# A change to a kernel

A Trainium2 kernel in Tile. Each change is traced through the code before it is run; then its result is given, and at the end why.

## The inputs

From the reference program:

~~~python
D_MODEL = 1024
BATCH = 1
SEQ = 1024
DEPTH = 1
HEAD_DIM = 64
W_FOX = (D_MODEL * 3 // 8) // HEAD_DIM * HEAD_DIM
N_HEADS_FOX = W_FOX // HEAD_DIM
CONV_CH = D_MODEL // 4
W_DIL = D_MODEL - W_FOX - CONV_CH
N_HEADS_DIL = W_DIL // HEAD_DIM
DILATION_PAIRS = ((128, 1), (512, 4), (2048, 16))
CONV_K = 31
FFN_CONV_K = 3
D_FF = ((8 * D_MODEL // 3 + 127) // 128) * 128
Q_BLOCK = 128
EPS = 1e-6
OFF_QA = 0
OFF_KA = OFF_QA + W_FOX
OFF_VA = OFF_KA + W_FOX
OFF_FA = OFF_VA + W_FOX
OFF_QB = OFF_FA + N_HEADS_FOX
OFF_KB = OFF_QB + W_DIL
OFF_VB = OFF_KB + W_DIL
OFF_GV = OFF_VB + W_DIL
OFF_GG = OFF_GV + CONV_CH
N_IN = OFF_GG + CONV_CH
kernel_name = 'hybrid_fox_dilated_conformer_convffn'
_first_inputs = setup_inputs
_narrow_inputs = setup_inputs
~~~

The reference program's inputs, by name, type and shape:

~~~text
x: float32 [1, 1024, 1024]
ln1_g: float32 [1, 1024]
w_in: float32 [1, 1024, 2822]
b_forget: float32 [1, 6]
g_out_fox: float32 [1, 384]
g_out_dil: float32 [1, 384]
conv_w: float32 [1, 31, 256]
conv_b: float32 [1, 256]
cnorm_g: float32 [1, 256]
cnorm_b: float32 [1, 256]
w_o: float32 [1, 1024, 1024]
ln2_g: float32 [1, 1024]
w_up: float32 [1, 1024, 5632]
ffn_conv_w: float32 [1, 3, 5632]
ffn_conv_b: float32 [1, 5632]
w_down: float32 [1, 2816, 1024]
g_final: float32 [1024]
~~~

## The kernel

This version passes the check below.

~~~python
from contextlib import ExitStack, nullcontext
import concourse.bass as bass
import concourse.tile as tile
from concourse import mybir
from concourse._compat import with_exitstack
F32 = mybir.dt.float32
F32R = mybir.dt.float32r
BF16 = mybir.dt.bfloat16
AF = mybir.ActivationFunctionType
ALU = mybir.AluOpType
PSUM = bass.MemoryType.PSUM
P = 128
S = 1024
D = 1024
DT = D // P
NT = S // P
HALF = 512
NFOX = 6
NPAIR = 3
DFF = 2816
NFF = DFF // P
EPS = 1e-6
W0, W1, W2, W3 = 1.0, 0.4, 1.4, 2.0
BIG = 1e30
NOUT1 = 8
N2 = 0
FE = (0, 6, 5, 4)
ORD = (1, 6, 7, 5, 4, 2, 3)
PARTS = ((0, 1, 2), (3, 4, 5), (6, 7, 8))
NPR = 9
LAST = 2 * NPR
NL = NFF - LAST
C_LN1, C_LN2, C_GF, C_GFOX, C_GDIL = 0, 8, 16, 24, 27
C_CB, C_CNG, C_CNB, C_CW = 30, 32, 34, 36
C_FW = C_CW + 62
C_FB = C_FW + 3 * 44
C_BF = C_FB + 44
N_PAR = C_BF + NFOX
@with_exitstack
def hybrid_trunk(ctx: ExitStack, tc: tile.TileContext, xT, par, win, wvf, wo, wup, wdn,
                 tri, ident, dtab, outT):
    nc = tc.nc
    V, A, G, T = nc.vector, nc.scalar, nc.gpsimd, nc.tensor
    cp = ctx.enter_context(tc.tile_pool(name="cp", bufs=1))
    wp = ctx.enter_context(tc.tile_pool(name="wp", bufs=4))
    ap_ = ctx.enter_context(tc.tile_pool(name="ap", bufs=16))
    dram = ctx.enter_context(tc.tile_pool(name="dram", bufs=1, space=bass.MemoryType.DRAM))
    A.preload_act_table_set("natural_log_exp_and_others")
    prm = cp.tile([P, N_PAR], F32, name="prm")
    g1c = cp.tile([P, DT], F32, name="g1c")
    A.dma_start(g1c, par[:, C_LN1:C_LN1 + DT])
    A.dma_start(prm, par)
    idf = cp.tile([P, P], F32, name="idf")
    A.dma_start(idf, ident)
    trf = cp.tile([P, P], F32, name="trf")
    A.dma_start(trf, tri)
    idb = cp.tile([P, P], BF16, name="idb")
    mkb = cp.tile([P, P], BF16, name="mkb")
    onf = cp.tile([P, P], F32, name="onf")
    V.memset(onf, 1.0)
    epst = cp.tile([P, 1], F32, name="epst")
    V.memset(epst, EPS)
    def ln_exp_set():
        tc.keep_in_program_order(A.preload_act_table_set("natural_log_exp_and_others"))
    def col(c):
        return prm[:, c:c + 1]
    def act_tile(name, dt=F32R):
        return ap_.tile([P, S], dt, tag="act", name=name, bufs=16)
    def pair_tile(name, shape=None, dt=F32R):
        return ap_.tile(shape or [P, S], dt, tag="pair", name=name, bufs=8)
    def load_w(src, kt, name, hi_eng=None, lo_eng=None):
        with tc.high_priority():
            raw = wp.tile([P, 4, P], F32, tag="raw", name=f"raw_{name}", bufs=2)
            nc.sync.dma_start(raw[:, 0:kt, :], src)
            hi = wp.tile([P, 4, P], F32R, tag="wh", name=f"wh_{name}", bufs=3)
            lo = wp.tile([P, 4, P], F32R, tag="wl", name=f"wl_{name}", bufs=3)
            if hi_eng is G:
                G.tensor_scalar(hi[:, 0:kt], raw[:, 0:kt], 1.0, 0.0, op0=ALU.mult, op1=ALU.add)
            elif hi_eng is V:
                V.tensor_copy(hi[:, 0:kt], raw[:, 0:kt])
            else:
                A.copy(hi[:, 0:kt], raw[:, 0:kt])
            (lo_eng or G).tensor_sub(lo[:, 0:kt], raw[:, 0:kt], hi[:, 0:kt].bitcast(F32))
        return [(hi[:, j, :], lo[:, j, :]) for j in range(kt)]
    def load_chunk(src, kt, name, **kw):
        w = []
        for k0 in range(0, kt, 4):
            n = min(4, kt - k0)
            w += load_w(src[:, k0:k0 + n, :], n, f"{name}_{k0}", **kw)
        return w
    def mm3(ps, w, x, sl, first, last):
        wh, wl = w
        xh, xl = x
        T.matmul(ps, lhsT=wh, rhs=xh[:, sl], start=first, stop=False)
        T.matmul(ps, lhsT=wh, rhs=xl[:, sl], start=False, stop=False)
        T.matmul(ps, lhsT=wl, rhs=xh[:, sl], start=False, stop=last)
    def mm_gen(ps, ws, xs, sl):
        n = len(ws)
        for i in range(n):
            mm3(ps, ws[i], xs[i], sl, i == 0, i == n - 1)
            yield
    def drain(gen):
        for _ in gen:
            pass
    def mm_all(ps, ws, xs, sl):
        drain(mm_gen(ps, ws, xs, sl))
    def colsum(ps, *srcs):
        for n, o in enumerate(srcs):
            T.matmul(ps, lhsT=onf, rhs=o, start=n == 0, stop=n == len(srcs) - 1)
    def rsqrt(out, ps, n_mean, v, t):
        V.tensor_scalar(v, ps, 1.0 / n_mean, EPS, op0=ALU.mult, op1=ALU.add)
        A.activation(t, v, AF.Ln)
        A.activation(out, t, AF.Exp, scale=-0.5)
        V.tensor_mul(t, out, out)
        V.tensor_mul(t, t, v)
        V.tensor_scalar(t, t, -0.5, 1.5, op0=ALU.mult, op1=ALU.add)
        V.tensor_mul(out, out, t)
    HS = [slice(0, HALF), slice(HALF, S)]
    with ExitStack() as cb_:
        bp = cb_.enter_context(tc.tile_pool(name="bp", bufs=1))
        ps1 = cb_.enter_context(tc.tile_pool(name="ps1", bufs=2, space=PSUM))
        def sp_tile(name, shape=None, dt=F32):
            return bp.tile(shape or [P, S], dt, tag="sp", name=name, bufs=4)
        def y_tile(name):
            return bp.tile([P, S], F32, tag="y", name=name, bufs=4)
        def mm_ps(name, n=HALF):
            return ps1.tile([P, HALF], F32, tag="mm", name=name, bufs=2)
        def s_ps(name):
            return ps1.tile([P, HALF], F32, tag="s", name=name, bufs=3)
        def pt_ps(name):
            return ps1.tile([P, HALF], F32, tag="pt", name=name, bufs=2)
        def half_rsqrt(out, ps, n_mean, name):
            v = bp.tile([P, HALF], F32, tag="ph", name=f"{name}v", bufs=2)
            t = bp.tile([P, HALF], F32, tag="pl", name=f"{name}t", bufs=2)
            rsqrt(out, ps, n_mean, v, t)
        w_first = [load_chunk(win[c], 8, f"w{c}", hi_eng=G if c == 12 else None) if False else None
                   for c in ()]
        order = (12, 14, 13, 15)
        xs = []
        acc = bp.tile([P, S], F32, tag="cbA", name="xacc", bufs=1)
        wq = [[], []]
        gps = [[mm_ps("gv0a"), mm_ps("gv0b")], [s_ps("gg0a"), s_ps("gg0b")]]
        sq = None
        for k in range(DT):
            xr = sp_tile(f"xr{k}")
            xh, xl = act_tile(f"xh{k}"), act_tile(f"xl{k}")
            parts = HS if k == 0 else [slice(0, S)]
            for n, sl in enumerate(parts):
                with tc.high_priority():
                    nc.sync.dma_start(xr[:, sl], xT[k][:, sl])
                if k in (0, 4):
                    for c in range(2) if k else (n,):
                        wq[c] += load_w(win[order[c]][:, k:k + 4, :], 4, f"w{order[c]}_{k}", hi_eng=G if k else V)
            for sl in parts:
                A.activation(xh[:, sl], xr[:, sl], AF.Identity, scale=g1c[:, k:k + 1])
                V.scalar_tensor_tensor(xl[:, sl], xr[:, sl], g1c[:, k:k + 1], xh[:, sl].bitcast(F32),
                                       op0=ALU.mult, op1=ALU.subtract)
            xs.append((xh, xl))
            for c in range(2):
                for i in range(2):
                    mm3(gps[c][i], wq[c][k], xs[k], HS[i], k == 0, k == DT - 1)
            if k == 0:
                A.activation(acc, xr, AF.Square)
            else:
                if k % 2 == 1:
                    sq = bp.tile([P, 2, S], F32, tag="VS", name=f"sq{k}", bufs=3)
                A.activation(sq[:, k % 2], xr, AF.Square)
                V.tensor_add(acc, acc, sq[:, k % 2])
        r1b = cp.tile([P, S], F32, tag="rb", name="r1b", bufs=1)
        for i in range(2):
            ps = pt_ps(f"r1ps{i}")
            colsum(ps, acc[:, HS[i]])
            half_rsqrt(r1b[:, HS[i]], ps, D, f"r1{i}")
        V.tensor_copy(idb, idf)
        V.tensor_scalar(mkb, trf, -BIG, BIG, op0=ALU.mult, op1=ALU.add)
        r1c = cp.tile([P, NT], F32, name="r1c")
        rps = pt_ps("r1cps")
        for t in range(NT):
            T.transpose(rps[:, 32 * t:32 * t + 32], r1b[0:32, P * t:P * t + P], idf[0:32, 0:32])
        V.tensor_copy(r1c, rps[:, 0:32 * NT].rearrange("p (t c) -> p t c", c=32)[:, :, 0])
        us = [y_tile(f"gv{c}") for c in range(2)]
        gsg = [y_tile(f"gg{c}") for c in range(2)]
        for i in range(2):
            A.copy(us[0][:, HS[i]], gps[0][i])
            V.tensor_copy(gsg[0][:, HS[i]], gps[1][i])
        V.tensor_mul(us[0], us[0], r1b)
        V.tensor_mul(gsg[0], gsg[0], r1b)
        yc = [bp.tile([P, S], F32, tag=f"yc{c}", name=f"yc{c}") for c in range(2)]
        def gates1():
            for dst, wi in ((us[1], 13), (gsg[1], 15)):
                w = load_chunk(win[wi], 8, f"w{wi}")
                for i in range(2):
                    ps = mm_ps(f"g{wi}_{i}")
                    mm_all(ps, w, xs, HS[i])
                    V.tensor_mul(dst[:, HS[i]], ps, r1b[:, HS[i]])
        def gate_mul(c):
            A.activation(gsg[c], gsg[c], AF.Sigmoid)
            ln_exp_set()
            V.tensor_mul(us[c], us[c], gsg[c])
        wv = []
        for g in range(4):
            raw = sp_tile(f"wvr{g}", [P, 2, 390])
            nc.sync.dma_start(raw, wvf[g])
            hi = pair_tile(f"wvh{g}", [P, 2, 390])
            lo = pair_tile(f"wvl{g}", [P, 2, 390])
            A.copy(hi, raw)
            (G if g % 2 else V).tensor_sub(lo, raw, hi.bitcast(F32))
            wv += [(hi[:, j, :], lo[:, j, :]) for j in range(2)]
        fg = cp.tile([P, NT, NFOX], F32, name="fg")
        VS = [bp.tile([P, NT, 4, 64], F32R, tag="VS", name=f"VS{p}", bufs=3) for p in range(NPAIR)]
        for t in range(NT):
            ps = mm_ps(f"vps{t}")
            sl = slice(P * t, P * t + P)
            for k in range(DT):
                (wh, wl), (xh, xl) = wv[k], xs[k]
                T.matmul(ps[:, 0:390], lhsT=xh[:, sl], rhs=wh, start=k == 0, stop=False)
                T.matmul(ps[:, 0:390], lhsT=xh[:, sl], rhs=wl, start=False, stop=False)
                T.matmul(ps[:, 0:390], lhsT=xl[:, sl], rhs=wh, start=False, stop=k == DT - 1)
            vf = bp.tile([P, 390], F32, tag="ev", name=f"vf{t}", bufs=2)
            A.activation(vf, ps[:, 0:390], AF.Identity, scale=r1c[:, t:t + 1])
            for p in range(NPAIR):
                src = vf[:, P * p:P * p + P].rearrange("p (h d) -> p h d", d=64)
                A.copy(VS[p][:, t, 0::3, :], src)
                G.tensor_sub(VS[p][:, t, 1:3, :], src, VS[p][:, t, 0::3, :].bitcast(F32))
            G.tensor_add(fg[:, t, :], vf[:, 384:390], prm[:, C_BF:C_BF + NFOX])
        def proj_q(pr, out):
            QA, QB = pair_tile(f"QA{pr}"), pair_tile(f"QB{pr}")
            out["Q"] = (QA, QB)
            w = load_chunk(win[pr if pr < 3 else pr + 3], 8, f"wq{pr}")
            for i in range(2):
                ps = mm_ps(f"qps{pr}_{i}")
                yield from mm_gen(ps, w, xs, HS[i])
                qs = bp.tile([P, HALF], F32, tag="ev", name=f"qs{pr}_{i}", bufs=2)
                V.scalar_tensor_tensor(qs, ps, -0.125, r1b[:, HS[i]], op0=ALU.mult, op1=ALU.mult)
                h = HS[i]
                A.copy(QA[0:64, h], qs[0:64])
                A.copy(QB[64:128, h], qs[64:128])
                G.tensor_sub(QA[64:128, h], qs[0:64], QA[0:64, h].bitcast(F32))
                G.tensor_sub(QB[0:64, h], qs[64:128], QB[64:128, h].bitcast(F32))
        def proj_k(pr, out):
            KA = pair_tile(f"KA{pr}")
            if pr in (2, 4):
                kk = bp.tile([P, 2, S], F32R, tag="VS", name=f"KBL{pr}", bufs=3)
                KB, KL = kk[:, 0, :], kk[:, 1, :]
            else:
                KB, KL = pair_tile(f"KB{pr}"), pair_tile(f"KL{pr}")
            out["K"], out["KL"] = (KA, KB), KL
            w = load_chunk(win[pr + 3 if pr < 3 else pr + 6], 8, f"wk{pr}")
            for i in range(2):
                ps = mm_ps(f"kps{pr}_{i}")
                for n, _ in enumerate(mm_gen(ps, w, xs, HS[i])):
                    yield
                    if i == 0 and n == 3:
                        out.pop("late", lambda: None)()
                ks = bp.tile([P, HALF], F32, tag="ev", name=f"ks{pr}_{i}", bufs=2)
                V.tensor_mul(ks, ps, r1b[:, HS[i]])
                h = HS[i]
                A.copy(KA[0:64, h], ks[0:64])
                A.copy(KB[64:128, h], ks[64:128])
                G.tensor_scalar(KA[64:128, h], ks[0:64], 1.0, 0.0, op0=ALU.mult, op1=ALU.add)
                G.tensor_scalar(KB[0:64, h], ks[64:128], 1.0, 0.0, op0=ALU.mult, op1=ALU.add)
                V.tensor_sub(KL[0:64, h], ks[0:64], KA[0:64, h].bitcast(F32))
                V.tensor_sub(KL[64:128, h], ks[64:128], KB[64:128, h].bitcast(F32))
        def proj_v(pr, out):
            VSp = bp.tile([P, NT, 4, 64], F32R, tag="VS", name=f"VS{pr}", bufs=3)
            out["V"] = VSp
            w = load_chunk(win[13 + pr], 8, f"wv{pr}")
            vss = []
            def turn_v(i, vs):
                tp = pt_ps(f"vtp{pr}_{i}")
                for j in range(4):
                    T.transpose(tp[:, P * j:P * j + P], vs[:, P * j:P * j + P], idf)
                src = tp.rearrange("p (t h d) -> p t h d", t=4, d=64)
                hi = VSp[:, 4 * i:4 * i + 4, 0::3, :]
                A.copy(hi, src)
                V.tensor_sub(VSp[:, 4 * i:4 * i + 4, 1:3, :], src, hi.bitcast(F32))
            for i in range(2):
                ps = mm_ps(f"vtps{pr}_{i}")
                yield from mm_gen(ps, w, xs, HS[i])
                vs = bp.tile([P, HALF], F32, tag="ev", name=f"vs{pr}_{i}", bufs=2)
                V.tensor_mul(vs, ps, r1b[:, HS[i]])
                if i == 1:
                    turn_v(0, vss[0])
                vss.append(vs)
            out["late"] = lambda: turn_v(1, vss[1])
        def proj(pr, out):
            yield from proj_q(pr, out)
            if pr >= 3:
                yield from proj_v(pr, out)
            else:
                out["V"] = VS[pr]
            yield from proj_k(pr, out)
        def attention(pr, a, bias, fox, y):
            Q, K, KL, VSp = a["Q"], a["K"], a["KL"], a["V"]
            steps = [(i, h) for i in range(NT // 2) for h in range(2)]
            ws = {}
            def scores(n):
                i, h = steps[n]
                ro = slice(64 * h, 64 * h + 64)
                nm = f"{pr}_{i}_{h}"
                ws[n] = []
                for j in range(2):
                    qi = 2 * i + j
                    nk = P * (qi + 1)
                    qsl = slice(P * qi, nk)
                    w = sp_tile(f"w{nm}_{j}")
                    mn = None
                    for c0 in range(0, nk, HALF):
                        m = min(HALF, nk - c0)
                        ks = slice(c0, c0 + m)
                        ps = s_ps(f"s{nm}_{j}_{c0}")
                        diag = fox and c0 + m == nk
                        T.matmul(ps[:, 0:m], lhsT=Q[h][:, qsl], rhs=K[h][:, ks], start=True, stop=False)
                        T.matmul(ps[:, 0:m], lhsT=Q[h][ro, qsl], rhs=KL[ro, ks], start=False, stop=not diag)
                        if diag:
                            T.matmul(ps[:, m - P:m], lhsT=mkb, rhs=idb, start=False, stop=True)
                        m2 = bp.tile([P, 1], F32, tag="mn", name=f"mn{nm}_{j}_{c0}", bufs=8)
                        b = bias[h][:, ks] if fox else bias[h][:, S - nk + c0:S - nk + c0 + m]
                        V.tensor_tensor_reduce(out=w[:, ks], in0=ps[:, 0:m], in1=b, scale=1.0,
                                               scalar=3.0e38 if mn is None else mn,
                                               op0=ALU.add, op1=ALU.min, accum_out=m2)
                        mn = m2
                    den = bp.tile([P, 1], F32, tag="den", name=f"den{nm}_{j}", bufs=4)
                    A.activation(w[:, 0:nk], w[:, 0:nk], AF.Exp, scale=-1.0, bias=mn, accum_out=den)
                    rd = bp.tile([P, 1], F32, tag="rd", name=f"rd{nm}_{j}", bufs=4)
                    V.reciprocal(rd, den)
                    G.tensor_scalar(w[:, 0:nk], w[:, 0:nk], rd, 1.0, op0=ALU.mult, op1=ALU.mult)
                    ws[n].append(w)
                    yield W0 if n < 2 else W1
            def turn(n, m):
                i, h = steps[n]
                nm = f"{pr}_{i}_{h}_{m}"
                blocks = [(2 * m, 0), (2 * m, 1), (2 * m + 1, 0), (2 * m + 1, 1)]
                if m == i:
                    blocks.pop(2)
                pt = pt_ps(f"pt{nm}")
                for b, (kt, j) in enumerate(blocks):
                    T.transpose(pt[:, P * b:P * b + P], ws[n][j][:, P * kt:P * kt + P], idf)
                w = P * len(blocks)
                ph = bp.tile([P, HALF], F32R, tag="ph", name=f"ph{nm}", bufs=2)
                pl = bp.tile([P, HALF], F32R, tag="pl", name=f"pl{nm}", bufs=2)
                A.copy(ph[:, 0:w], pt[:, 0:w])
                V.tensor_sub(pl[:, 0:w], pt[:, 0:w], ph[:, 0:w].bitcast(F32))
                return ph, pl
            def values(n, m, av, phl):
                i, h = steps[n]
                for kk in range(2):
                    kt = 2 * m + kk
                    vt = VSp[:, kt, 2 * h:2 * h + 2, :].rearrange("p f d -> p (f d)")
                    full = m < i or kk == 0
                    o = av[:, 0:256] if full else av[:, P:256]
                    r = slice(256 * kk, 256 * kk + 256 if full else 384)
                    T.matmul(o, lhsT=vt, rhs=phl[0][:, r], start=kt == 0, stop=False)
                    T.matmul(o, lhsT=vt, rhs=phl[1][:, r], start=False, stop=kt == 2 * i + 1)
            yield from scores(0)
            yield from scores(1)
            for n, (i, h) in enumerate(steps):
                ro = slice(64 * h, 64 * h + 64)
                rx = slice(64 - 64 * h, 128 - 64 * h)
                av = ps1.tile([P, 256], F32, tag="av", name=f"av{pr}_{i}_{h}", bufs=1)
                prev = None
                for m in range(i + 1):
                    cur = turn(n, m)
                    yield W2 if n + 2 < len(steps) else W3
                    if prev is not None:
                        values(n, m - 1, av, prev)
                    prev = cur
                if n + 2 < len(steps):
                    yield from scores(n + 2)
                values(n, i, av, prev)
                tmp = bp.tile([P, 256], F32, tag="yt", name=f"yt{pr}_{i}_{h}", bufs=1)
                A.copy(tmp[ro], av[rx])
                V.tensor_add(y[ro, 256 * i:256 * i + 256], av[ro], tmp[ro])
        def mix(main, fill, units):
            due = 0.0
            for weight in main:
                due += weight * units / (4 * W0 + 12 * W1 + 12 * W2 + 8 * W3)
                while due >= 1:
                    due -= 1
                    next(fill, None)
        at = {pr: {} for pr in range(6)}
        def small(name):
            return cp.tile([P, NT * NFOX], F32, name=name)
        fgv = fg.rearrange("p t h -> p (t h)")
        ab, z, t2, pl_ = small("lf_a"), small("lf_z"), small("lf_t"), small("lf_p")
        V.tensor_scalar(ab, fgv, -1.0, None, op0=ALU.mult)
        V.tensor_tensor(ab, ab, fgv, op=ALU.min)
        A.activation(z, ab, AF.Exp)
        V.tensor_scalar(t2, z, 2.0, None, op0=ALU.add)
        V.reciprocal(t2, t2)
        V.tensor_mul(z, z, t2)
        V.tensor_mul(t2, z, z)
        V.tensor_scalar(pl_, t2, 1.0 / 17, None, op0=ALU.mult)
        for n in (15, 13, 11, 9, 7, 5, 3):
            V.scalar_tensor_tensor(pl_, pl_, 1.0 / n, t2, op0=ALU.add, op1=ALU.mult)
        V.scalar_tensor_tensor(pl_, pl_, 1.0, z, op0=ALU.add, op1=ALU.mult)
        V.tensor_scalar(ab, fgv, 0.0, None, op0=ALU.min)
        V.scalar_tensor_tensor(ab, pl_, -2.0, ab, op0=ALU.mult, op1=ALU.add)
        def decay_sums():
            nn = NT * NFOX
            cps = pt_ps("cps")
            T.matmul(cps[:, 0:nn], lhsT=trf, rhs=ab, start=True, stop=False)
            for t in range(NT - 1):
                n = NT - 1 - t
                T.matmul(cps[:, NFOX * (t + 1):nn].rearrange("p (t h) -> p t h", h=NFOX), lhsT=onf,
                         rhs=ab[:, NFOX * t:NFOX * t + NFOX].rearrange("p (o h) -> p o h", o=1)
                         .broadcast_to([P, n, NFOX]), start=False, stop=t == NT - 2)
            csum = small("lf_c")
            V.tensor_copy(csum, cps[:, 0:nn])
            ctp = pt_ps("ctp")
            T.transpose(ctp[0:nn, 0:P], csum, idf)
            ct = cp.tile([nn, P], F32, name="ct")
            V.tensor_copy(ct, ctp[0:nn, 0:P])
            cd = dram.tile([NT, NFOX, P], F32, name="cd")
            nc.sync.dma_start(cd.rearrange("t h s -> (t h) s"), ct)
            return cd
        def decay(h):
            t = cp.tile([P, S], F32, tag="rb2", name=f"cb{h}", bufs=1) if h % 2 else \
                bp.tile([P, S], F32, tag="cbA", name=f"cb{h}", bufs=1)
            src = st["cd"][:, h, :].rearrange("(o t) s -> o t s", o=1)
            nc.sync.dma_start(t.rearrange("p (t s) -> p t s", s=P), src.broadcast_to([P, NT, P]))
            return t
        def conv_taps(c):
            wc, u, y = C_CW + 31 * c, us[c], yc[c]
            V.tensor_scalar(y, u, col(wc + 30), col(C_CB + c), op0=ALU.mult, op1=ALU.add)
            for d in range(1, 31):
                V.scalar_tensor_tensor(y[:, d:], u[:, 0:S - d], col(wc + 30 - d), y[:, d:],
                                       op0=ALU.mult, op1=ALU.add)
        def conv_norm(i):
            if True:
                ps = pt_ps(f"cmu{i}")
                colsum(ps, yc[0][:, HS[i]], yc[1][:, HS[i]])
                for c in range(2):
                    V.scalar_tensor_tensor(yc[c][:, HS[i]], ps, -1.0 / 256, yc[c][:, HS[i]],
                                           op0=ALU.mult, op1=ALU.add)
                q = [bp.tile([P, HALF], F32, tag="ph" if c else "pl", name=f"cq{i}{c}", bufs=2)
                     for c in range(2)]
                for c in range(2):
                    A.activation(q[c], yc[c][:, HS[i]], AF.Square)
                ps = pt_ps(f"cvar{i}")
                colsum(ps, *q)
                rb = bp.tile([P, HALF], F32, tag="ev", name=f"crb{i}", bufs=2)
                half_rsqrt(rb, ps, 256, f"cr{i}")
                for c in range(2):
                    G.tensor_mul(yc[c][:, HS[i]], yc[c][:, HS[i]], rb)
            for c in range(2) if i else ():
                A.activation(yc[c], yc[c], AF.Silu, scale=col(C_CNG + c), bias=col(C_CNB + c))
            if i:
                ln_exp_set()
        def group_norm(ys, i, name, eng):
            q = [bp.tile([P, HALF], F32, tag=("pl", "ph")[c % 2], name=f"{name}q{i}{c}", bufs=2)
                 for c in range(3)]
            for c in range(3):
                A.activation(q[c], ys[c][:, HS[i]], AF.Square)
            for c in range(1, 3):
                eng.tensor_add(q[0], q[0], q[c])
            ps = pt_ps(f"{name}ps{i}")
            colsum(ps, q[0])
            rb = bp.tile([P, HALF], F32, tag="ev", name=f"{name}r{i}", bufs=2)
            half_rsqrt(rb, ps, 384, f"{name}{i}")
            for c in range(3):
                eng.tensor_mul(ys[c][:, HS[i]], ys[c][:, HS[i]], rb)
        dil_tab = None
        yf, yd = [], []
        yhl = [None] * DT
        def split(dst, src, g=None, parts=(slice(0, S),)):
            if yhl[dst] is None:
                yhl[dst] = act_tile(f"yh{dst}"), act_tile(f"yl{dst}")
            h, l = yhl[dst]
            for sl in parts:
                if g is None:
                    A.copy(h[:, sl], src[:, sl])
                    G.tensor_sub(l[:, sl], src[:, sl], h[:, sl].bitcast(F32))
                else:
                    A.activation(h[:, sl], src[:, sl], AF.Identity, scale=col(g))
                    V.scalar_tensor_tensor(l[:, sl], src[:, sl], col(g), h[:, sl].bitcast(F32),
                                           op0=ALU.mult, op1=ALU.subtract)
        x1 = []
        def x1_tile(e):
            x1.append(pair_tile(f"x1_{e}", dt=F32))
            nc.sync.dma_start(x1[e], xT[e])
        CF = (6, 7, 0, 1, 2)
        def out1(e):
            x1_tile(e)
            w = load_chunk(wo[e][:, 6:8], 2, f"woc_{e}") + load_chunk(wo[e][:, 0:3], 3, f"wof_{e}")
            for i in range(2):
                ps = mm_ps(f"oc_{e}_{i}")
                yield from mm_gen(ps, w, [yhl[k] for k in CF], HS[i])
                V.tensor_add(x1[e][:, HS[i]], ps, x1[e][:, HS[i]])
        gate_mul(0)
        gates1()
        gate_mul(1)
        st = {}
        def fill1():
            yield from proj_q(2, at[2])
            conv_norm(0)
            at[2]["V"] = VS[2]
            yield from proj_k(2, at[2])
            conv_norm(1)
        def fill3():
            yield from proj_q(4, at[4])
            group_norm(yf, 0, "rf", G)
            yield from proj_v(4, at[4])
            group_norm(yf, 1, "rf", G)
            yield from proj_k(4, at[4])
        def last_fill():
            for e in range(3):
                yield from out1(e)
        drain(proj_q(0, at[0]))
        st["cd"] = decay_sums()
        at[0]["V"] = VS[0]
        drain(proj_k(0, at[0]))
        for pr in range(6):
            fox = pr < 3
            y = cp.tile([P, S], F32, tag="rb2", name="y4", bufs=1) if pr == 4 else y_tile(f"y{pr}")
            (yf if fox else yd).append(y)
            if fox:
                bias = [decay(2 * pr), decay(2 * pr + 1)]
            elif pr == 3:
                dil_tab = bp.tile([P, S], F32, tag="cbA", name="dil_tab", bufs=1)
                nc.sync.dma_start(dil_tab, dtab)
                bias = [dil_tab, dil_tab]
            if pr == 1:
                fill = fill1()
            elif pr == 3:
                fill = fill3()
            elif pr < 5:
                fill = proj(pr + 1, at[pr + 1])
            else:
                fill = last_fill()
            mix(attention(pr, at[pr], bias, fox, y), fill, (32, 32, 48, 48, 48, 30)[pr])
            drain(fill)
            if pr == 0:
                for c in range(2):
                    conv_taps(c)
            if pr == 4:
                for c in range(2):
                    split(6 + c, yc[c])
                for c in range(3):
                    split(c, yf[c], C_GFOX + c)
        for i in range(2):
            group_norm(yd, i, "rd", V)
            for c in range(3):
                split(3 + c, yd[c], C_GDIL + c, [HS[i]])
        for e in range(3, NOUT1):
            drain(out1(e))
        for e in range(NOUT1, DT):
            x1_tile(e)
    fp = ctx.enter_context(tc.tile_pool(name="fp", bufs=1, reuse_waits="tile"))
    ps2 = ctx.enter_context(tc.tile_pool(name="ps2", bufs=8, space=PSUM, reuse_waits="tile"))
    def bank(name):
        return ps2.tile([P, HALF], F32, tag="up", name=name, bufs=8)
    def cb_tile(name, shape=None, dt=F32):
        return fp.tile(shape or [P, 2, HALF], dt, tag="cb", name=name, bufs=12)
    def hid_tile(tag, name, shape=None, dt=F32R):
        return fp.tile(shape or [P, S], dt, tag="x", name=name, bufs=4)
    def ur_tile(name, shape=None):
        return fp.tile(shape or [P, S], F32, tag="ur", name=name, bufs=2)
    ring = []
    START = "RwwwwRw"
    def raw_tile(name, shape=None):
        ring.append(START[len(ring)] if len(ring) < len(START) else ring[-7])
        if ring[-1] == "R":
            return wp.tile(shape or [P, 4, P], F32, tag="raw", name=name, bufs=2)
        return fp.tile(shape or [P, 4, P], F32, tag="rw2", name=name, bufs=5)
    def load_res(src, kt, name):
        with tc.high_priority():
            raw = fp.tile([P, 4, P], F32, tag="rw2", name=f"raw_{name}", bufs=5)[:, 0:kt]
            nc.sync.dma_start(raw, src)
            t = cb_tile(f"res_{name}", [P, 2, 4, P], F32R)
            hi, lo = t[:, 0, 0:kt], t[:, 1, 0:kt]
            A.copy(hi, raw)
            G.tensor_sub(lo, raw, hi.bitcast(F32))
        return [(hi[:, j, :], lo[:, j, :]) for j in range(kt)]
    tb = [hid_tile("x", f"tb{k}", [P, 2, HALF], F32) for k in range(4)]
    acc2 = ur_tile("acc2")
    sq2 = ur_tile("sq2", [P, 2, HALF])
    r2b = cp.tile([P, S], F32, tag="rb", name="r2b", bufs=1)
    r2vt = cp.tile([P, 2, HALF], F32, tag="rb2", name="r2vt", bufs=1)
    comb = {}
    def half_pair(name, pool, dt=F32):
        if pool == "a":
            return ap_.tile([P, 2, HALF], dt, tag="act", name=name, bufs=16)
        return cb_tile(name, None, dt)
    def comb_tile(b, k, pool):
        comb[b, k] = half_pair(f"{b}_{k}", pool, F32R)
    def comb_split(b, k, src, eng):
        t = comb[b, k]
        A.copy(t[:, 0, :], src)
        eng.tensor_sub(t[:, 1, :], src, t[:, 0, :].bitcast(F32))
    def wsum(j, src=None, n=4):
        if src is None:
            src = {11: wup[j][:, 0:4], 12: wup[j][:, 4:8],
                   21: wup[NFF + j][:, 0:4], 22: wup[NFF + j][:, 4:8]}
        def tile_(name):
            return raw_tile(f"{name}_{j}")[:, 0:n]
        def block(b):
            t = tile_(f"a{b}")
            nc.sync.dma_start(t, src[b])
            return t
        with tc.high_priority() if j not in (0, 1) else nullcontext():
            a11, a21, a22 = block(11), block(21), block(22)
            s1 = tile_("s1")
            V.tensor_add(s1, a21, a22)
            s2 = tile_("s2")
            V.tensor_sub(s2, s1, a11)
            V.tensor_sub(a21, a11, a21)
            a12 = block(12)
            s4 = tile_("s4")
            V.tensor_sub(s4, a12, s2)
        return {1: a11, 2: a12, 3: s4, 4: a22, 5: s1, 6: s2, 7: a21}
    wod = {}
    def out2(e, i):
        ps = bank(f"o2_{e}_{i}")
        if i == 0 and e < 2:
            w = load_chunk(wo[e][:, 3:6], 3, f"od{e}")
        else:
            if e not in wod:
                wod[e] = load_res(wo[e][:, 3:6], 3, f"od{e}")
            w = wod[e]
        mm_all(ps, w, yhl[3:6], HS[i])
        x_ = x1[e][:, HS[i]]
        V.tensor_add(x_, ps, x_)
        q = sq2[:, e % 2, :] if e else acc2[:, HS[i]]
        A.activation(q, x_, AF.Square)
        if 0 < e < DT - 1:
            (V if e > 4 else G).tensor_add(acc2[:, HS[i]], acc2[:, HS[i]], q)
    def norm2(i):
        ps = bank(f"r2ps{i}")
        colsum(ps, acc2[:, HS[i]], sq2[:, 1, :])
        with tc.high_priority():
            rsqrt(r2b[:, HS[i]], ps, D, r2vt[:, 0, :], r2vt[:, 1, :])
    for e in range(DT):
        out2(e, 0)
    ws0 = wsum(0)
    r1w = load_res(wup[1][:, 0:4], 4, "u1a"), load_res(wup[1][:, 4:8], 4, "u1b")
    for b in ("b11", "b21"):
        for k in range(4):
            comb_tile(b, k, "a")
    g1 = [half_pair(f"g1_{k}", "aacc"[k]) for k in range(4)]
    for e in range(DT):
        out2(e, 1)
        if e == N2:
            norm2(0)
        A.activation(g1[e % 4][:, e // 4, :], x1[e][:, HS[1]], AF.Identity, scale=col(C_LN2 + e))
    for r, b in enumerate(("b11", "b21")):
        for k in range(4):
            V.scalar_tensor_tensor(tb[k][:, r, :], x1[4 * r + k][:, HS[0]], col(C_LN2 + 4 * r + k),
                                   r2b[:, HS[0]], op0=ALU.mult, op1=ALU.mult)
            comb_split(b, k, tb[k][:, r, :], G if k % 2 else V)
    PROD = {1: "b11", 2: "b21", 3: "b22", 4: "t4", 5: "t1", 6: "t2", 7: "t3"}
    FULL = slice(0, HALF)
    def wsplit(j, n, t, nk=4):
        with tc.high_priority():
            hi = wp.tile([P, 4, P], F32R, tag="wh", name=f"wh{j}_{n}", bufs=3)[:, 0:nk]
            lo = wp.tile([P, 4, P], F32R, tag="wl", name=f"wl{j}_{n}", bufs=3)[:, 0:nk]
            A.copy(hi, t)
            G.tensor_sub(lo, t, hi.bitcast(F32))
        return [(hi[:, k, :], lo[:, k, :]) for k in range(nk)]
    def prod(ps, n, w, late=False, x=None):
        x = x or [comb[PROD[n], k] for k in range(4)]
        x = [(t[:, 0, :], t[:, 1, :]) for t in x]
        if late:
            for k in range(4):
                T.matmul(ps, lhsT=w[k][0], rhs=x[k][0], start=k == 0, stop=False)
                T.matmul(ps, lhsT=w[k][1], rhs=x[k][0], start=False, stop=False)
            for k in range(4):
                T.matmul(ps, lhsT=w[k][0], rhs=x[k][1], start=False, stop=k == 3)
            return
        for k in range(len(w)):
            mm3(ps, w[k], x[k], FULL, k == 0, k == len(w) - 1)
    def early(j, ws, w, then=lambda: None):
        X, X2 = bank(f"x{j}"), bank(f"xx{j}")
        prod(X, 1, w[0])
        then()
        prod(X2, 2, w[1])
        return dict(m={1: X, 2: X2}, ws=ws)
    pre = {0: early(0, ws0, [wsplit(0, n, ws0[n]) for n in (1, 2)], lambda: norm2(1)),
           1: early(1, None, r1w)}
    b11, b21 = [[tb[k][:, r, :] for k in range(4)] for r in range(2)]
    b12, b22 = [[g1[k][:, r, :] for k in range(4)] for r in range(2)]
    g2 = [half_pair(f"g2_{k}", "a") for k in range(4)]
    t3, t2 = [[g2[k][:, r, :] for k in range(4)] for r in range(2)]
    r2h = r2b[:, HS[1]]
    COMB = (("t3", "aacc"), ("t2", "cccc"), ("b22", "cccc"), ("t1", "aaaa"), ("t4", "aacc"))
    for b, pools in COMB:
        for k in range(4):
            comb_tile(b, k, pools[k])
    for k in range(4):
        (G if k % 2 else V).tensor_sub(t3[k], b22[k], b12[k])
    for k in range(4):
        V.tensor_mul(t3[k], t3[k], r2h)
        G.tensor_mul(b22[k], b22[k], r2h)
    for k in range(4):
        V.tensor_add(t2[k], t3[k], b11[k])
        comb_split("t3", k, t3[k], V)
    t1, t4 = b12, b21
    for k in range(4):
        V.tensor_sub(t1[k], b22[k], t2[k])
        G.tensor_sub(t4[k], t2[k], b21[k])
        comb_split("b22", k, b22[k], G)
        comb_split("t2", k, t2[k], V)
    for k in range(4):
        comb_split("t1", k, t1[k], V)
    for k in range(4):
        comb_split("t4", k, t4[k], V if k % 2 else G)
    free = {"a": 0, "c": 0}
    place = {("b11", k): "a" for k in range(4)} | {("b21", k): "a" for k in range(4)}
    for b, pools in COMB:
        place |= {(b, k): pools[k] for k in range(4)}
    def slot_tile(name, shape, dt=F32):
        pool = max(free, key=lambda p: free[p])
        assert free[pool] > 0
        free[pool] -= 1
        if pool == "a":
            return ap_.tile(shape, dt, tag="act", name=name, bufs=16), pool
        return cb_tile(name, shape, dt), pool
    def x_tile(name):
        return fp.tile([P, 2, HALF], F32, tag="x", name=name, bufs=4)
    td = [dram.tile([P, 7, HALF], F32, tag=f"td{p}", name=f"td{p}") for p in range(NPR)]
    hd = [dram.tile([P, S], F32, tag=f"hd{p}", name=f"hd{p}") for p in range(NL)]
    def up(j, pre=None, order=ORD, then=lambda n: None):
        ws = pre["ws"] if pre else wsum(j)
        urg, urv = ur_tile(f"urg{j}"), ur_tile(f"urv{j}")
        sc = cp.tile([P, 2, HALF], F32, tag="rb2", name=f"sc{j}", bufs=1)
        u1, u2 = sc[:, 0, :], sc[:, 1, :]
        h0, h1, g0, g1 = urv[:, HS[0]], urv[:, HS[1]], urg[:, HS[0]], urg[:, HS[1]]
        M = dict(pre["m"]) if pre else {}
        rules = [
            (1, (), lambda: A.copy(u1, M[1])),
            (5, (), lambda: A.copy(h1, M[5])),
            (2, (0,), lambda: V.tensor_add(g0, M[2], u1)),
            (6, (0,), lambda: V.tensor_add(u2, M[6], u1)),
            (7, (3,), lambda: V.tensor_add(h0, M[7], u2)),
            (5, (1, 4), lambda: V.tensor_add(u2, u2, h1)),
            (5, (5,), lambda: V.tensor_add(h1, h1, h0)),
            (4, (6,), lambda: V.tensor_sub(h0, h0, M[4])),
            (3, (5,), lambda: V.tensor_add(g1, M[3], u2)),
        ]
        done = set()
        def evict():
            for n, (m, need, f) in enumerate(rules):
                if n not in done and m in M and done.issuperset(need):
                    f()
                    done.add(n)
        for n in (7, 6, 3, 5, 4) if pre else order:
            w = wsplit(j, n, ws[n])
            M[n] = bank(f"m{n}_{j}")
            prod(M[n], n, w, late=j == 0)
            evict()
            then(n)
            if later:
                later.pop(0)()
        assert len(done) == len(rules)
        gate(j, urg, urv)
    cvs, later = {}, []
    def gate(j, urg, urv):
        cg = cp.tile([P, S], F32, tag="rb", name=f"cg{j}", bufs=1)
        cvs[j] = x_tile(f"cv{j}")
        cv = cvs[j].rearrange("p i s -> p (i s)")
        for ur, cc, ch in ((urg, cg, j), (urv, cv, NFF + j)):
            wc = C_FW + 3 * ch
            A.activation(cc, ur, AF.Identity, scale=col(wc + 2), bias=col(C_FB + ch))
            for d in (1, 2):
                V.scalar_tensor_tensor(cc[:, d:], ur[:, 0:S - d], col(wc + 2 - d), cc[:, d:],
                                       op0=ALU.mult, op1=ALU.add)
        A.activation(cg, cg, AF.Silu)
        V.tensor_mul(cv, cv, cg)
        if j >= LAST:
            nc.sync.dma_start(hd[j - LAST], cv)
        elif j % 2:
            p, b1, b2 = j // 2, cvs.pop(j - 1), cvs.pop(j)
            b11, b12, b21, b22 = b1[:, 0], b1[:, 1], b2[:, 0], b2[:, 1]
            ta, tb = x_tile(f"ta{p}"), x_tile(f"tb{p}")
            t2, t3, t1, t4 = ta[:, 0], ta[:, 1], tb[:, 0], tb[:, 1]
            later.extend([lambda: None] * 4 + [
                lambda: G.tensor_sub(t3, b22, b12),
                lambda: nc.sync.dma_start(td[p][:, 0, :], b11),
                lambda: (G.tensor_sub(t1, b12, b11), nc.sync.dma_start(td[p][:, 5:7, :], b2)),
                lambda: G.tensor_add(t2, t3, b11),
                lambda: G.tensor_sub(t4, t2, b21),
                lambda: nc.sync.dma_start(td[p][:, 1:3, :], ta),
                lambda: nc.sync.dma_start(td[p][:, 3:5, :], tb),
            ])
    hc = {}
    jobs = [(g, n, p) for g in range(len(PARTS)) for n in ORD for p in PARTS[g]]
    loaded = {}
    def feed():
        while jobs and sum(free.values()):
            g, n, p = jobs.pop(0)
            i = ORD.index(n)
            c = (i + 1) // 2
            if (p, c) not in loaded:
                t = loaded[p, c] = x_tile(f"tr{p}_{c}")
                if c:
                    nc.sync.dma_start(t, td[p][:, 2 * c - 1:2 * c + 1, :])
                else:
                    nc.sync.dma_start(t[:, 0], td[p][:, 0, :])
            src = loaded[p, c][:, (i + 1) % 2 if c else 0]
            t, pool = slot_tile(f"hc{p}_{n}", [P, 2, HALF], F32R)
            hc[p, n] = t, pool
            A.copy(t[:, 0, :], src)
            (V if (i + p) % 2 else G).tensor_sub(t[:, 1, :], src, t[:, 0, :].bitcast(F32))
    def release(n):
        for k in range(4):
            free[place[PROD[n], k]] += 1
        feed()
    up(0, pre[0])
    pre[1]["ws"] = wsum(1)
    up(1, pre[1])
    for j in range(2, NFF - 1):
        up(j)
    up(NFF - 1, then=release)
    ln_exp_set()
    us_ = [ur_tile(f"u2_{m}", [P, 2, HALF]) for m in range(2)]
    for g, prs in enumerate(PARTS):
        nk = len(prs)
        k0 = 2 * prs[0]
        for m in range(4):
            ka, kb = slice(k0, k0 + nk), slice(k0 + nk, k0 + 2 * nk)
            ws = wsum(f"d{g}_{m}", {11: wdn[m][:, ka], 12: wdn[m][:, kb],
                                    21: wdn[m + 4][:, ka], 22: wdn[m + 4][:, kb]}, nk)
            u2 = us_[m // 2][:, m % 2, :]
            c11, c12, c21, c22 = [x1[m + 4 * r][:, HS[i]] for r in range(2) for i in range(2)]
            for n in ORD:
                w = wsplit(f"d{g}_{m}", n, ws[n], nk)
                ps = bank(f"d{n}_{g}_{m}")
                prod(ps, n, w, x=[hc[p, n][0] for p in prs])
                with tc.high_priority():
                    if n == 1 and g == 0:
                        A.copy(u2, ps)
                    for c in {1: (c11, u2), 2: (c11,), 3: (c12,), 4: (), 5: (c12, c22), 6: (u2,), 7: (c21, c22)}[n]:
                        if (n, g) != (1, 0) or c is not u2:
                            V.tensor_add(c, ps, c)
                    if n == 4:
                        V.tensor_sub(c21, c21, ps)
                if m == 3:
                    for p in prs:
                        free[hc[p, n][1]] += 1
                    feed()
            if g == len(PARTS) - 1:
                for c in (c12, c21, c22):
                    G.tensor_add(c, c, u2)
    def late_tile(name, shape, dt=F32):
        return ap_.tile(shape, dt, tag="act", name=name, bufs=16)
    hlast = []
    for j in range(NL):
        raw = x_tile(f"hr{j}").rearrange("p i s -> p (i s)")
        nc.sync.dma_start(raw, hd[j])
        hh, hl = (slot_tile(f"h{n}{j}", [P, S], F32R)[0] for n in "hl")
        hlast.append((hh, hl))
        for h in HS:
            A.copy(hh[:, h], raw[:, h])
            (G if j % 2 else V).tensor_sub(hl[:, h], raw[:, h], hh[:, h].bitcast(F32))
    wl_ = []
    for e in range(DT):
        wt = slot_tile(f"wl{e}", [P, 2, 4, P], F32R)[0]
        raw = raw_tile(f"rl{e}")[:, 0:NL]
        nc.sync.dma_start(raw, wdn[e][:, LAST:NFF, :])
        A.copy(wt[:, 0, 0:NL], raw)
        (G if e % 2 else V).tensor_sub(wt[:, 1, 0:NL], raw, wt[:, 0, 0:NL].bitcast(F32))
        wl_.append([(wt[:, 0, k, :], wt[:, 1, k, :]) for k in range(NL)])
    QW, QN = 256, S // 256
    def finish(q, fa, sq):
        qsl = slice(QW * q, QW * q + QW)
        ps = bank(f"fps{q}")
        colsum(ps[:, 0:QW], fa[:, 0, :], sq)
        rf_ = fa[:, 1, :]
        rsqrt(rf_, ps[:, 0:QW], D, fa[:, 2, :], fa[:, 3, :])
        for g in range(2):
            o = slot_tile(f"fo{q}_{g}", [P, 4, QW])[0]
            for e4 in range(4):
                x_ = x1[4 * g + e4][:, qsl]
                if e4 < 3 - (g and q == QN - 1):
                    V.scalar_tensor_tensor(o[:, e4, :], x_, col(C_GF + 4 * g + e4), rf_,
                                           op0=ALU.mult, op1=ALU.mult)
                else:
                    G.tensor_mul(o[:, e4, :], x_, rf_)
            nc.sync.dma_start(outT[4 * g:4 * g + 4, :, qsl].rearrange("e p s -> p e s"), o)
    todo = None
    assert sum(free.values()) == 12
    free.update(a=12, c=8)
    for q in range(QN):
        qsl = slice(QW * q, QW * q + QW)
        fa = slot_tile(f"fa{q}", [P, 4, QW])[0]
        fs = slot_tile(f"fs{q}", [P, 4, QW])[0]
        facc = fa[:, 0, :]
        dl = []
        for e in range(DT):
            dl.append(bank(f"dl{q}_{e}"))
            if q == 0:
                for k in range(NL - 1):
                    mm3(dl[e][:, 0:QW], wl_[e][k], hlast[k], qsl, k == 0, False)
        for e in range(DT):
            ps = dl[e][:, 0:QW]
            for k in range(NL - 1 if q == 0 else 0, NL):
                mm3(ps, wl_[e][k], hlast[k], qsl, k == 0, k == NL - 1)
            x_ = x1[e][:, qsl]
            with tc.high_priority() if q == QN - 1 else nullcontext():
                V.tensor_add(x_, ps, x_)
                sq = facc
                if e > 0:
                    sq = fs[:, e % 4, :]
                A.activation(sq, x_, AF.Square)
                if 0 < e < DT - 1:
                    (V if q == QN - 1 and e > 5 else G).tensor_add(facc, facc, sq)
            if e % 4 == 3 or (q, e) == (QN - 1, DT - 2):
                A.activation(x_, x_, AF.Identity, scale=col(C_GF + e))
            if e == FE[q] and todo is not None:
                finish(*todo)
        todo = (q, fa, sq)
    finish(*todo)
def kernel(x, ln1_g, w_in, b_forget, g_out_fox, g_out_dil, conv_w, conv_b, cnorm_g, cnorm_b,
           w_o, ln2_g, w_up, ffn_conv_w, ffn_conv_b, w_down, g_final):
    import numpy as np
    import concourse.bacc as bacc
    from concourse.bass_utils import run_bass_kernel_spmd
    def arr(a):
        return np.asarray(a, dtype=np.float32)
    def cols(v):
        return arr(v).reshape(-1, P).T
    def chunks(w):
        k, n = w.shape
        return np.ascontiguousarray(w.reshape(k // P, P, n // P, P).transpose(2, 1, 0, 3))
    wi = arr(w_in)[0]
    blocks = [wi[:, 0:384], wi[:, 384:768], wi[:, 1158:1542], wi[:, 1542:1926],
              wi[:, 2310:2566], wi[:, 2566:2822], wi[:, 1926:2310]]
    win = chunks(np.concatenate(blocks, axis=1))
    wvf = np.ascontiguousarray(wi[:, 768:1158].reshape(4, 2, P, 390).transpose(0, 2, 1, 3))
    wo = chunks(arr(w_o)[0])
    wup = chunks(arr(w_up)[0])
    wdn = chunks(arr(w_down)[0])
    order = [2 * p + r for g in PARTS for r in range(2) for p in g] + list(range(LAST, NFF))
    wdn = np.ascontiguousarray(wdn[:, :, order, :])
    par = np.concatenate([
        cols(ln1_g), cols(ln2_g), cols(g_final), cols(g_out_fox), cols(g_out_dil),
        cols(conv_b), cols(cnorm_g), cols(cnorm_b),
        arr(conv_w)[0].T.reshape(2, P, 31).transpose(1, 0, 2).reshape(P, 62),
        arr(ffn_conv_w)[0].T.reshape(44, P, 3).transpose(1, 0, 2).reshape(P, 132),
        cols(ffn_conv_b),
        np.broadcast_to(arr(b_forget)[0], (P, NFOX)),
    ], axis=1)
    xT = np.ascontiguousarray(arr(x)[0].T.reshape(DT, P, S))
    idx = np.arange(P)
    tri = (idx[:, None] <= idx[None, :]).astype(np.float32)
    delta = (S - P) + idx[:, None] - np.arange(S)[None, :]
    mult = ((delta >= 0) & (delta <= 128)).astype(np.int64) \
        + ((delta >= 0) & (delta <= 512) & (delta % 4 == 0)) \
        + ((delta >= 0) & (delta <= 2048) & (delta % 16 == 0))
    dtab = np.where(mult > 0, -np.log(np.maximum(mult, 1)), BIG).astype(np.float32)
    ins = dict(xT=xT, par=np.ascontiguousarray(par), win=win, wvf=wvf, wo=wo, wup=wup, wdn=wdn,
               tri=tri, ident=np.eye(P, dtype=np.float32), dtab=dtab)
    nc = bacc.Bacc("TRN2", target_bir_lowering=False, num_devices=1)
    aps = {k: nc.dram_tensor(f"in_{k}", v.shape, F32, kind="ExternalInput").ap() for k, v in ins.items()}
    aps["outT"] = nc.dram_tensor("outT", (DT, P, S), F32, kind="ExternalOutput").ap()
    with tile.TileContext(nc) as tc:
        hybrid_trunk(tc, **aps)
    r = run_bass_kernel_spmd(nc, [{f"in_{k}": v for k, v in ins.items()}], core_ids=[0])
    return np.ascontiguousarray(r.results[0]["outT"].reshape(D, S).T).reshape(1, S, D)
~~~

## The check

Each version is built for the chip and then run in the instruction-level simulator with its race detector on. The run must end, and the outputs must be finite and agree with the reference within bounds. A version can fail by a data race, a semaphore race, a deadlock, NaN or inf, wrong values, a read of memory that it has not written, or a refusal by the build. The simulator fills memory that was never written with NaN and refuses most reads of bytes that still belong to an earlier tile. Tile gives a tile its slot at its first write; tiles of one tag take their slots in the order in which the code first writes them, while other ready work may be reordered; a deadlock over slots is found when the kernel is built.

## Change 1, to the kernel above

~~~diff
--- before.py
+++ after.py
@@ -697,7 +697,7 @@
     t1, t4 = b12, b21
     for k in range(4):
         V.tensor_sub(t1[k], b22[k], t2[k])
-        G.tensor_sub(t4[k], t2[k], b21[k])
+        V.tensor_sub(t4[k], t2[k], b21[k])
         comb_split("b22", k, b22[k], G)
         comb_split("t2", k, t2[k], V)
     for k in range(4):
@@ -773,12 +773,12 @@
             b11, b12, b21, b22 = b1[:, 0], b1[:, 1], b2[:, 0], b2[:, 1]
             ta, tb = x_tile(f"ta{p}"), x_tile(f"tb{p}")
             t2, t3, t1, t4 = ta[:, 0], ta[:, 1], tb[:, 0], tb[:, 1]
-            later.extend([lambda: None] * 4 + [
-                lambda: G.tensor_sub(t3, b22, b12),
+            later.extend([lambda: None] * 0 + [
+                lambda: V.tensor_sub(t3, b22, b12),
                 lambda: nc.sync.dma_start(td[p][:, 0, :], b11),
-                lambda: (G.tensor_sub(t1, b12, b11), nc.sync.dma_start(td[p][:, 5:7, :], b2)),
-                lambda: G.tensor_add(t2, t3, b11),
-                lambda: G.tensor_sub(t4, t2, b21),
+                lambda: (V.tensor_sub(t1, b12, b11), nc.sync.dma_start(td[p][:, 5:7, :], b2)),
+                lambda: V.tensor_add(t2, t3, b11),
+                lambda: V.tensor_sub(t4, t2, b21),
                 lambda: nc.sync.dma_start(td[p][:, 1:3, :], ta),
                 lambda: nc.sync.dma_start(td[p][:, 3:5, :], tb),
             ])
~~~

### Trace

1. The hunks.
- Hunk 1: `tensor_sub(t4[k], t2[k], b21[k])` moves from GpSimd to VectorE. It touches `tb[k][:, 1]` (tag "x", with `t4 = b21`) and `g2[k][:, 1]` (tag "act").
- Hunk 2: the four empty lambdas in `later` go, and the subtractions and the addition for `t3`, `t1`, `t2`, `t4` move to VectorE. It touches tag "x" (`bufs=4`: `cv`, `ta`, `tb`, `tr`, `hr`), `td[p]`, and the points where `later.pop(0)()` traces them. No shape, bank or index changes.

2. Hunk 1. All operands are fp32 SBUF `[128, 512]` starting at partition 0, so both inputs start in one quadrant. The output overlaps `in1` exactly, element for element. `t2[k]` is written earlier by `V.tensor_add(t2[k], t3[k], b11[k])` and `b21[k]` by the `scalar_tensor_tensor` into `tb[k][:, r, :]`. The Trainium skill (VectorE: DVE Perf Modes) warns that a same-engine read-after-write needs a semaphore. Tile generates it from the tile accesses, so the reads are ordered.

3. Pops per `up`. The loop runs `if later: later.pop(0)()` once per product: 5 times for j = 0, 1 (with `pre`), and 7 times (`ORD`) for j ≥ 2. `later` is filled in `gate(j)` for odd j < `LAST` = 18, that is j = 1, 3, …, 17 and p = 0…8.
- Before: 11 entries. `up(j+1)` popped 4 empties, `t3`, the `b11` DMA and `t1` with the `b2` DMA. `up(j+2)` popped the other 4.
- After: 7 entries, all popped within `up(j+1)`, which has j+1 ≥ 2 and so 7 pops. The relative order of the seven is unchanged.

4. Are the values right in the new positions? `t3` reads `b22`, `b12` of `cv1`, `cv0`, which `V.tensor_mul(cv, cv, cg)` finished in `gate`. `t2` reads `t3`, traced at pop 1, and `t4` reads `t2`, traced at pop 4. The `ta` DMA (pop 6) follows `t3` and `t2`, and the `tb` DMA (pop 7) follows `t1` and `t4`. Nothing writes `cv0` or `cv1` afterwards. The lambdas capture locals of their own `gate` call. The `td` layout is [b11, t2, t3, t1, t4, b21, b22] as before, and both engines do fp32 add and subtract.

5. Can tag "x" run out of its 4 slots? The first-write order is now cv0, cv1, ta0 (pop 1), tb0 (pop 3), cv2, cv3, ta1, tb1, and so on. The early `tb0..3` from `hid_tile` have their last readers in `comb_split("t4", …)`, before `up(0)`.
- First trip: cv0, cv1, ta0, tb0 fill four slots. cv2 is first written by ScalarE in `gate(2)`, after pop 7.
- By then every reader is traced. cv0 is read by `t3`, the DMA, `t1` and `t2`. cv1 is read by `t3`, the DMA and `t4`. ta0 is read by `t2`, `t4` and its DMA, and tb0 by its DMA.
- None of these readers needs cv2, so all four slots free.
- Middle trip, p = 4: cv8 and cv9 live, ta4 and tb4 take the slots left by pair 3, whose DMAs were traced in `up(8)`. The peak is 4.
- The old order had cv2 written while cv0, cv1, ta0, tb0 could all be live, with release coming from `up(3)`. The new order removes that pressure.

6. Can VectorE stall in a cycle? `t3` now sits at the first pop of `up(j+1)`, among the `evict` adds that free "up" banks. It needs a slot for `ta`. For p = 1 the live tiles are cv2 and cv3. The other two slots are held by pair-0 tiles whose releases depend on VectorE instructions and SP DMAs traced in `up(2)`, which is earlier. Those DMAs depend only on earlier VectorE work, so no wait points forward in program order. On SP, the `td` stores share the queue with the `wsum` loads. `wsum(j+1)` is traced before the pops, and the stores wait on nothing from `up(j+2)`.

7. What went with the empty lambdas? They emit no instruction and hold no wait. GpSimd keeps its `wsplit` subtractions, which read none of these tiles.

8. Last trip. `gate(17)` fills `later`, `up(18)` drains it, and `td[8]` is fully written. cv18, cv19 and cv20 each go out by `dma_start(hd[j - LAST], cv)` and free. In `up(21)`, `release` calls `feed`, which loads `td[p]` into `tr` tiles. Every `td` write was traced three `up` calls earlier, and `td` is a pool tile that Tile tracks. The `free` counts do not involve `later`, so `assert sum(free.values()) == 12` sees the same arithmetic.

9. Weighing. No new operand touches PSUM, all are legal on VectorE, and no space grows. The riskiest new access is the first write of `ta` and `tb` into tag "x" at the start of `up(j+1)` on VectorE. It is closed by `later.pop(0)()` running 7 times against 7 entries, which traces the previous pair's last readers before the next `cv` is written. A remaining risk is a slot cycle from scheduler reordering, and step 6 found no forward dependency for one. The version is expected to pass.

Verdict before the run: it passes the check (chance of passing: 90 in 100).

### Result

The version passed the check.

## Why change 1 passed

A near version deadlocked:

~~~text
DeadlockException: Deadlock detected!
Tile tb0_6433 (needed by I-6628, InstTensorTensor from kernel.py::779) is waiting for a slot of tag 'x' of pool 'fp' (bufs=4); all of that tag's slots are held by cv0_6301, cv1_6423, cv2_6583, ta0_6432.
Tile urg4_6771 (needed by I-6883, InstTensorTensor from kernel.py::732) is waiting for a slot of tag 'ur' of pool 'fp' (bufs=2); all of that tag's slots are held by urv3_6608, urv4_6772.
Tile sc5_6931 (needed by I-6949, InstTensorCopy from kernel.py::730) is waiting for a slot of tag 'rb2' of pool 'cp' (bufs=1); all of that tag's slots are held by sc4_6773.
[cut]
~~~

From that version to this one:

~~~diff
--- before.py
+++ after.py
@@ -698,5 +698,5 @@
     for k in range(4):
         V.tensor_sub(t1[k], b22[k], t2[k])
-        G.tensor_sub(t4[k], t2[k], b21[k])
+        V.tensor_sub(t4[k], t2[k], b21[k])
         comb_split("b22", k, b22[k], G)
         comb_split("t2", k, t2[k], V)
@@ -774,10 +774,10 @@
             ta, tb = x_tile(f"ta{p}"), x_tile(f"tb{p}")
             t2, t3, t1, t4 = ta[:, 0], ta[:, 1], tb[:, 0], tb[:, 1]
-            later.extend([lambda: None] * 5 + [
-                lambda: G.tensor_sub(t3, b22, b12),
+            later.extend([lambda: None] * 0 + [
+                lambda: V.tensor_sub(t3, b22, b12),
                 lambda: nc.sync.dma_start(td[p][:, 0, :], b11),
-                lambda: (G.tensor_sub(t1, b12, b11), nc.sync.dma_start(td[p][:, 5:7, :], b2)),
-                lambda: G.tensor_add(t2, t3, b11),
-                lambda: G.tensor_sub(t4, t2, b21),
+                lambda: (V.tensor_sub(t1, b12, b11), nc.sync.dma_start(td[p][:, 5:7, :], b2)),
+                lambda: V.tensor_add(t2, t3, b11),
+                lambda: V.tensor_sub(t4, t2, b21),
                 lambda: nc.sync.dma_start(td[p][:, 1:3, :], ta),
                 lambda: nc.sync.dma_start(td[p][:, 3:5, :], tb),
~~~

The weak place is tag "x" (`bufs=4`). With cv0 and cv1 live, ta0 and tb0 take the last two slots, so both must be first written before cv2, which `gate(2)` writes after the 7 pops of `up(2)`. This follows from the code and the check's rule that tiles of one tag are first written in code order.

`t1` first writes `tb` and sits third in the list. With `[lambda: None] * 0` that is pop 3. The passing kernel's `* 4` put it at pop 7, the last safe position.

The near version's `* 5` makes it pop 8, the first pop of `up(3)`, after cv2. The message shows this: tb0 waits for "x", held by cv0, cv1, cv2 and ta0. None can free. cv0 is read by `t1`, the stalled write itself (likely I-6628). cv1 is read by `t4`, which writes `tb`. cv2 is read by pair 1, whose `ta1` needs a slot too. ta0 is read by `t4`. The 'ur' and 'rb2' waits are likely downstream.

The padding count explains the deadlock. The GpSimd-to-VectorE move plays no part in the message; `* 5` on VectorE was not run. The simulator pass settles nothing about the chip.

The trace in hindsight. Step 5 decided it: the order cv0, cv1, ta0 (pop 1), tb0 (pop 3), cv2, peak 4, with step 3's recounted 7 pops against 7 entries.

Step 5's last line is loose: "cv2 written while cv0, cv1, ta0, tb0 could all be live" cannot happen with 4 slots; cv2 waited for a slot, the earliest being cv0's after its last reader `t2`, popped first in `up(3)`.

Step 8 is false in "three `up` calls earlier": that holds for `td[8]` (`up(18)` to `up(21)`); `td[0]` was traced in `up(2)`, 19 calls earlier.

Step 7 missed that the padding count sets tb0's place against cv2, safe up to 4. The pass settles step 9's reordering doubt for this build.

To carry over. When a change shifts deferred work between loop trips, list the first-write order of the shared tag and check that each tile whose write frees older slots comes before the next tile that would fill the last slot.
